# A change to a kernel

A Trainium2 kernel in raw Bass. Each change is traced through the code before it is run; then its result is given, and at the end why.

## The inputs

From the reference program:

~~~python
D_MODEL = 1024
BATCH = 1
SEQ = 256
DEPTH = 1
HEAD_DIM = 64
W_BR = D_MODEL // 2
N_BRANCH = 3
H_A = W_BR // HEAD_DIM
MOBA_BLOCK = 256
MOBA_TOPK = 3
MOBA_QCHUNK = 32
DIL_PAIRS = ((128, 1), (512, 4), (2048, 16))
N_DIL = len(DIL_PAIRS)
H_B = W_BR // HEAD_DIM
DIL_QCHUNK = 64
H_C = W_BR // HEAD_DIM
KV_C = 2
SWA_WINDOW = 128
N_BUCKETS = 32
REL_MAX_DIST = 2048
H_TOT = H_A + N_DIL * H_B + H_C
OFF_A = 0
OFF_B = H_A
OFF_C = H_A + N_DIL * H_B
EPS = 1e-6
NEG_INF = -1e30
SPLIT_SIZES = ([W_BR] * 4
               + [N_DIL * W_BR] * 3 + [W_BR]
               + [W_BR, KV_C * HEAD_DIM, KV_C * HEAD_DIM, W_BR]
               + [N_BRANCH * D_MODEL])
C_IN = int(sum(SPLIT_SIZES))
SPLIT_POINTS = [int(v) for v in np.cumsum(SPLIT_SIZES)[:-1]]
D_MIX = D_MODEL
ATTN_HEADS = (D_MIX // 2) // HEAD_DIM
ATTN_DIM = ATTN_HEADS * HEAD_DIM
CONV_DIM = D_MIX - ATTN_DIM
CONV_K = 3
IDX_HEADS = 8
IDX_DIM = 64
IDX_SCALE = (IDX_DIM ** -0.5) * (IDX_HEADS ** -0.5)
def setup_inputs(seed=0):
    out = dict(first_inputs(seed))
    for name, value in second_inputs(seed + 1).items():
        if name != "x":
            out[name + "_2"] = value
    return out
def setup_inputs(seed=0):
    import zlib
    import numpy as np
    out = dict(_drawn_inputs(seed))
    spreads = {}
    factors = {'ln_g': 3.984,
     'qk_g': 5.259,
     'sinks': 56.136,
     'norm1_g_2': 8.825,
     'q_norm_g_2': 64.0,
     'k_norm_g_2': 64.0,
     'kidx_norm_g_2': 48.888,
     'norm2_g_2': 8.0,
     'w_router_2': 3.931,
     'router_bias_2': 8.0,
     'w1_2': 3.971,
     'w3_2': 3.718,
     'w2_2': 3.7,
     'ws1_2': 3.541,
     'ws3_2': 3.36,
     'ws2_2': 3.353}
    for name, (base, spread) in spreads.items():
        noise = np.random.default_rng([zlib.crc32(name.encode()), seed]).standard_normal(out[name].shape)
        drawn = base * np.exp(spread * noise) if base else spread * noise
        out[name] = __import__('jax').numpy.asarray(drawn.astype(out[name].dtype))
    for name, factor in factors.items():
        out[name] = (out[name] * factor).astype(out[name].dtype)
    return out
~~~

## The kernel

This version passes the check below. Parts that the changes do not touch are left out, as marked.

~~~python
import math
import numpy as np
import concourse.bass as bass
from concourse import mybir
from contextlib import ExitStack
F32 = mybir.dt.float32
F32R = mybir.dt.float32r
I32 = mybir.dt.int32
ALU = mybir.AluOpType
ACT = mybir.ActivationFunctionType
AX = mybir.AxisListType
P = 128
TOK = 256
NT = TOK // P
DM = 1024
KT = DM // P
HD = 64
W_BR = 512
WK = W_BR // P
EPS = 1e-6
NEG = -1e30
TAKEN = -3e38
N_EXP = 64
ED = 256
FT = ED // P
TOP_KEYS = 64
TOPK_STEPS = 1 + 2 * TOP_KEYS // 8 + 2
SCALE = HD ** -0.5
IDX_SCALE = (64 ** -0.5) * (8 ** -0.5)
ROUTED = 2.5
NREL = 383
NREL_PAD = 384
CH = 512
N_ADA = 6 * DM // CH
C_ID, C_CAUS, C_FREQ, C_TRI, C_IOTA, C_THR_ROW = 0, 128, 384, 392, 520, 648
C_COL, C_EXP, C_THR, C_N = 776, 777, 778, 779
FAR = 1000.0
CHUNKS = (
# ... lines 39 to 48 left out
N_QP, N_KP = 20, 18
V_COLS = 512 + 1536 + 128
def units_of(n):
    b, h = n // 8, n % 8
    if b == 0:
        return [(h // 2, h // 2, h % 2, 64 * h, h)]
    if b == 1:
        return [(4 + 4 * g + h // 2, 4 + 4 * g + h // 2, h % 2, 512 + 512 * g + 64 * h, 8 + 8 * g + h)
                for g in range(3)]
    return [(16 + h // 2, 16 + h // 4, h % 2, 2048 + 64 * (h // 4), 32 + h)]
FILL = [3] * 4 + [2] * 4 + [2, 1, 2] + [2, 2, 2, 1, 1] + [0, 2, 1, 1, 1, 1, 1, 0]
SUMS = {n: 4 for n in range(1, 11)} | {16: 8}
POOL_SPLIT = ("w_in_2", 5)
SPLIT_OF = {"proj": "w_in", "out1": "w_out", "proj2": "w_in_2", "out2": "w_out_2"}
PIECES = KT // 2
# ... lines 64 to 79 left out
    for it in steps:
        if it[0] in SPLIT_OF and (SPLIT_OF[it[0]], it[1]) not in jobs:
            jobs.append((SPLIT_OF[it[0]], it[1]))
    s = []
    for it in steps:
# ... lines 85 to 89 left out
        if it[0] not in SPLIT_OF and it[0] != "branch":
# ... lines 91 to 93 left out
        if (it[0] in SPLIT_OF and it[-1] == NT - 1 and not last_gate) or (it[0] == "branch" and it[2:] == (1, 1)):
# ... lines 95 to 104 left out
def make_schedule():
    s = [("start",)]
    groups = fill_groups()
    def take(k):
        for _ in range(k):
            if groups:
                s.extend(groups.pop(0))
# ... lines 112 to 114 left out
    def modulation(k):
        for _ in range(k):
            if ada:
                _, c, part = ada.pop(0)
                s.append(("ada", c, part))
                if part == 2 and c:
                    s.append(("ada_out", c - 1))
# ... lines 122 to 162 left out
    s.append(("turn2", 1))
    for n in range(24, 32, 2):
        s += [("score", n), ("score", n + 1), ("score_rest", n), ("score_rest", n + 1)]
        if n > 24:
            s += [("flip", n - 2), ("flip", n - 1)]
        take(1)
        if n > 24:
            s += [("value", n - 2), ("value", n - 1)]
    s += [("flip", 30), ("flip", 31), ("value", 30), ("value", 31), ("mix_conv",), ("turn_branch", 3)]
    s.extend(("out2", hf, t) for hf in range(2) for t in range(NT))
    s.append(("norm", 1))
    s.append(("router",))
    return with_splits(s)
SCHEDULE = make_schedule()
RING = 2
JOBS, JOB = [], {}
LAST_STEP, FIRST_AT, LAST_AT = {}, {}, {}
def weights_used(it):
    if it[0] == "split":
        return it[1], it[2]
    return {"ada": ("w_ada", it[1]), "branch": ("w_branch", it[1])}[it[0]] if it[0] in ("ada", "branch") else None
# ... lines 184 to 194 left out
SPLITS = [k for k in JOBS if k[0] not in ("w_ada", "w_branch")]
# ... lines 196 to 198 left out
RING_OFFSET = -JOB["shared_up",] % RING
BANKED = [it for it in SCHEDULE if it[0] in SPLIT_OF or it[0] == "branch"]
RESULTS = [it[1:] if it[0] == "drain" else it for it in SCHEDULE if it[0] not in SPLIT_OF and it[0] != "branch"]
USE = {it: n for n, it in enumerate(BANKED)}
HEADS = [it[1] for it in SCHEDULE if it[0] == "score"]
UNITS = [(n, g) for n in HEADS for g in range(len(units_of(n)) if n < 24 else 1)]
UNIT = {ng: u for u, ng in enumerate(UNITS)}
N_BIAS = sum(n < 24 for n, _ in UNITS)
BIAS_SLOTS = 5
LAST_USE = {(SPLIT_OF[it[0]], it[1]): n for n, it in enumerate(BANKED) if it[0] in SPLIT_OF}
ROPE_ROWS = ((16, 25), (0, 16))
TURNED_ROWS = ((2, 3), (0, 1))
TURNS = []
# ... lines 212 to 222 left out
TURN = {it: n for n, it in enumerate(TURNS)}
NORMED = [it for it in BANKED if (it[0] == "proj" and CHUNKS[it[1]][0] in ("q", "k", "kv"))
          or (it[0] == "proj2" and CHUNKS2[it[1]][0] in ("q2", "k2", "kiwi"))]
NTH_NORM = {it: n for n, it in enumerate(NORMED)}
GATED = [it for it in BANKED if it[0] == "proj" and CHUNKS[it[1]][0] == "silu"]
NTH_GATE = {it: n for n, it in enumerate(GATED)}
SIGMOIDS = [it for it in BANKED if it[0] == "proj" and CHUNKS[it[1]][0] == "gate"]
BRANCHED = [it for it in BANKED if it[0] == "branch"]
BODY = 4
UP, DOWN = 2 * KT * ED, FT * DM
N_SMALL = 15
N_LATE = 6
NV = 2 * N_EXP
MAX_WORK = N_EXP + TOK * 8 // (P + 1)
def build(nc, a, out):
    ctx = ExitStack()
    with ctx:
        def sb(name, shape, dt=F32, stack=ctx):
            return stack.enter_context(nc.sbuf_tensor(name, shape, dt))
        sems = {}
        def S(name):
            if name not in sems:
                sems[name] = ctx.enter_context(nc.semaphore(name))
            return sems[name]
        ctx.enter_context(nc.allow_non_contiguous_dma(reason="small vectors onto partitions"))
        rel_dram = nc.dram_tensor("rel_rows", (40, NREL_PAD), F32, kind="Internal").ap()
        place_rows = nc.dram_tensor("place_rows", (NV, TOK), F32, kind="Internal").ap()
        place_cols = nc.dram_tensor("place_cols", (P, NV, 3 * NT), F32, kind="Internal").ap()
        h2_rows = nc.dram_tensor("h2_rows", (TOK, DM), F32, kind="Internal").ap()
# ... lines 252 to 268 left out
        qn = sb("qn", [P, 2, CH])
# ... lines 270 to 275 left out
        L = sb("logits", [P, 2, 3, 386], F32, attention)
        PT = sb("probsT", [P, 2, 3, 384], F32, attention)
# ... lines 278 to 286 left out
        V = sb("V", [P, NT, V_COLS], F32, first)
        O = sb("O", [P, 2, NT, W_BR], F32, first)
        OT = sb("OT", [P, WK, TOK], F32, first)
        G = sb("merged", [P, NT, DM], F32, first)
# ... lines 291 to 342 left out
        R = sb("rows2", [P, NT, 26, HD], F32, mixer)
        rt = sb("rope_tmp", [P, 4, 25, 8], F32, mixer)
        wi = sb("wi", [P, NT, 8], F32, mixer)
# ... lines 346 to 370 left out
        bank = [ctx.enter_context(nc.psum_tensor(f"bank{i}", [P, 512], F32)) for i in range(8)]
        proj_b, score_b, flip_b, value_b, turn_b = bank[0:2], bank[2:4], bank[4:6], bank[6], bank[7]
        wide_b = [turn_b, score_b[0]]
        acc_b, up_b, y_b = bank[0:4], bank[4:6], bank[6:8]
        hidden_b, turned_b = bank[4], bank[5]
        gather_b = [y_b[0], y_b[1], hidden_b, turned_b]
        block = ctx.enter_context(nc.Block())
# ... lines 378 to 391 left out
        def split_kind(name, arg):
            w = {"w_in": CHUNKS, "w_in_2": CHUNKS2}[name][arg][2] if name in ("w_in", "w_in_2") else CH
            return {CH: "k8", 256: "kv", 72: "kiwi"}[w], w
        def raw_up(buf, kh, m):
            return buf[:, UP // 2 * m:UP // 2 * (m + 1)].rearrange("p (k n) -> p k n", k=KT)[:, 4 * kh:4 * kh + 4, :]
        def logits_of(n):
            h = n - 24
            return L[:, n % 2] if n < 24 else L[:, h % 2, h // 2 % 2:h // 2 % 2 + 1]
        def bank_taken(eng, n):
            eng.wait_ge(S(f"bank_free_{n % 2}"), n // 2 + 1)
        def job_ready(eng, j):
            eng.wait_ge(S(f"ring_loaded_{j % RING}"), 16 * (2 if JOBS[j][0] == "shared_up" else 1)
                        + 16 * sum(1 for i in range(j % RING, j, RING)))
        @block.sync
        def _(sp):
            d_rows = "(p k) n -> p k n"
            def load(j):
                kind, arg = JOBS[j][0], JOBS[j][1:]
                done = S(f"ring_loaded_{j % RING}")
                if j >= RING:
# ... lines 412 to 414 left out
                    elif last[0] == "branch":
                        sp.wait_ge(S("bank_full"), USE[last] + 1)
                    elif last[0] == "split":
                        sp.wait_ge(S("w_lo"), PIECES * (SPLITS.index(last[1:3]) + 1))
# ... lines 419 to 479 left out
            def load_columns(i, r):
                v = sp.value_load(work[0:1, bass.ds(i + 1 + NV, 1)], min_val=0, max_val=NV - 1)
                sp.dma_start(col4[:, r, :].unsqueeze(1), place_cols[:, bass.ds(v, 1), :]).then_inc(S(f"columns_loaded_{r}"), 16)
            def load_entry(i, r):
                e = sp.value_load(work[0:1, bass.ds(i + 1, 1)], min_val=0, max_val=N_EXP - 1)
                for m, name in enumerate(("w1_2", "w3_2")):
                    src = a[name][0].rearrange("e (p k) n -> p e (k n)", k=KT)[:, bass.ds(e, 1), :]
                    sp.dma_start(raw[:, 1 - r % 2][:, UP // 2 * m:UP // 2 * (m + 1)].unsqueeze(1), src)\
                      .then_inc(S(f"up_loaded_{r}"), 16)
                src = a["w2_2"][0].rearrange("e (p f) n -> p e (f n)", f=FT)[:, bass.ds(e, 1), :]
                sp.dma_start(raw[:, 1 - r % 2][:, UP:].unsqueeze(1), src).then_inc(S(f"down_loaded_{r}"), 16)
                v = sp.value_load(work[0:1, bass.ds(i + 1 + NV, 1)], min_val=0, max_val=NV - 1)
                sp.dma_start(row4[:, r, :], place_rows[bass.ds(v, 1), :].to_broadcast([P, TOK])).then_inc(S(f"row_loaded_{r}"), 16)
                load_columns(i + 2, (r + 2) % BODY)
# ... lines 494 to 517 left out
            def inverse_root(width, count, ready, nth, done):
                gp.wait_ge(S(ready), nth)
                gp.tensor_scalar(msum[:, 0:width], msum[:, 0:width], 1.0 / count, EPS, ALU.mult, ALU.add)\
                  .then_inc(S("mean_eps"), 1)
                inverse_root.n += 1
                gp.wait_ge(S("mean_eps"), inverse_root.n)
                gp.tensor_tensor(rstd[:, 0:width], msum[:, 0:width], half_neg[:, 0:width], ALU.pow)\
                  .then_inc(S(done), 1)
# ... lines 526 to 571 left out
            def make_pick(i, r, loads):
                gp.wait_ge(S("consts_loaded"), 16)
                gp.wait_ge(S(f"columns_loaded_{r}"), 16 * loads)
                if not (isinstance(i, int) and i < 2):
                    gp.wait_ge(S("tokens_product"), i - 1)
                gp.sem_inc(S("picks_begun"), 1)
                for t in range(NT):
                    gp.tensor_scalar(pick[:, r % 2, t, :], consts[:, C_IOTA:C_IOTA + P], col4[:, r, t:t + 1], None, ALU.is_equal)\
                      .then_inc(S("pick_ready"), 1)
            def gather_rows(i, r):
                gp.wait_ge(S("h2_stored"), 16 * NT)
                gp.wait_ge(S("tokens_ready"), i + 1)
                if not (isinstance(i, int) and i < 2):
                    gp.wait_ge(S("rows_turned_in_1"), i - 1)
                gp.sem_inc(S("gathers_begun"), 1)
                gp.indirect_dma_start(out=xg[:, r % 2, :], out_offset=None, in_=h2_rows,
                                      in_offset=bass.IndirectOffsetOnAxis(ap=tok[:, r, 0:1], axis=0))\
                  .then_inc(S(f"rows_gathered_{r}"), 16)
# ... lines 590 to 609 left out
        def _(act):
            def x_square(x, t, nth):
                if nth >= 1:
                    act.wait_ge(S("x_rstd"), nth)
                    act.wait_ge(S("x_scaled"), nth)
                act.activation(spare[:, 0:DM], x[:, t, :], ACT.Square, accum_out=msum[:, 0:1]).then_inc(S("x_squared"), 1)
            def round_turned_x(it):
                for t in range(NT):
                    for q in range(2):
                        n = 2 * t + q
                        act.wait_ge(S("turn_free"), TURN[it + (t, q)] + 1)
                        act.activation(a_parts[0][:, 4 * q:4 * q + 4, t * P:(t + 1) * P],
                                       turned_x[n % 2].rearrange("p (b n) -> p b n", b=4), ACT.Copy)\
                           .then_inc(S("a_hi"), 1)
# ... lines 624 to 626 left out
            for it in RESULTS:
# ... lines 628 to 661 left out
                if it[0] in ("proj", "proj2"):
# ... lines 663 to 665 left out
                    if it in NTH_NORM:
# ... lines 667 to 669 left out
                        if m >= 1:
                            act.wait_ge(S("head_sums"), m)
                        act.activation(sq[:, 0:w], ps[:, 0:w], ACT.Square).then_inc(S("squared"), 1)
                    if kind in ("v", "v2", "xc"):
                        t = it[2]
                        o = {"v": lambda: V[:, t, dst:dst + 512], "v2": lambda: V2[:, t, :],
                             "xc": lambda: xcT[:, 2 * t:2 * t + 2, :].rearrange("p c n -> p (c n)")}[kind]()
                        act.wait_ge(S("bank_full"), n + 1)
                        act.activation(o, ps[:, :], ACT.Copy).then_inc(S(f"bank_free_{n % 2}"), 1)
                    if kind in ("silu", "gate"):
                        act.wait_ge(S("bank_full"), n + 1)
                        if kind == "gate":
# ... lines 682 to 684 left out
                            act.activation(gates[:, m % 2, :], ps[:, :], ACT.Tanh, scale=0.5)\
                               .then_inc(S(f"bank_free_{n % 2}"), 1)
                        else:
                            m = NTH_GATE[it]
                            if m >= 1:
                                bank_taken(act, USE[GATED[m - 1]])
                            act.activation(egate[:, :], ps[:, :], ACT.Tanh, scale=0.5).then_inc(S("gate_tanh"), 1)
                if it[0] == "turn":
                    k = TURN[it]
# ... lines 694 to 707 left out
                if it[0] == "turn_branch":
                    i = it[1]
                    dst = OT if i < 3 else a_parts[0][:, WK:2 * WK, :]
                    for t in range(NT):
                        k = TURN[it + (t,)]
                        act.wait_ge(S("turned"), k + 1)
                        if i in (1, 2) and t == 0:
                            act.wait_ge(S("bank_full"), USE[("branch", i - 1, 1, 1)] + 1)
                        act.activation(dst[:, :, t * P:(t + 1) * P],
                                       turn_b[:, :].rearrange("p (b n) -> p b n", b=4), ACT.Copy,
                                       scale=0.5 if i < 3 else 1.0).then_inc(S("turn_free" if i < 3 else "a_hi"), 1)
                if it[0] == "turn_merged":
                    for t in range(NT):
                        for q in range(2):
                            act.wait_ge(S("turned"), TURN[it + (t, q)] + 1)
                            act.activation(a_parts[0][:, 4 * q:4 * q + 4, t * P:(t + 1) * P],
                                           wide_b[q][:, :].rearrange("p (b n) -> p b n", b=4), ACT.Copy, scale=0.5)\
                               .then_inc(S("a_hi"), 1)
                if it[0] == "turn2":
                    for g in TURNED_ROWS[it[1]]:
                        for t in range(NT):
                            act.wait_ge(S("turned"), TURN[it + (g, t)] + 1)
                            nb = 4 if g < 3 else 1
                            act.activation(T2[:, 4 * g:4 * g + nb, t * P:(t + 1) * P],
                                           turn_b[:, 0:P * nb].rearrange("p (b n) -> p b n", b=nb), ACT.Copy,
                                           scale=SCALE if g == 0 else 1.0).then_inc(S("turn_free"), 1)
                if it[0] == "angles":
                    act.wait_ge(S("angles_ready"), 1)
# ... lines 736 to 753 left out
                if it[0] == "flip":
# ... lines 755 to 757 left out
                    for g in range(ng):
                        u = UNIT[n, g]
                        act.wait_ge(S("flipped"), u + 1)
                        if i >= 2:
                            act.wait_ge(S("value_product"), 2 * (i - 1))
                        act.activation(PT[:, i % 2, g, :], flip_b[u % 2][:, 0:384], ACT.Copy).then_inc(S("probsT"), 1)
                if it[0] == "router":
                    act.wait_ge(S("router_args"), 2)
                    act.activation(rexp[:, :, :, :], rarg[:, :, :, :], ACT.Exp).then_inc(S("router_exp"), 1)
            for t in range(NT):
                for q in range(2):
                    act.wait_ge(S("h2_turned"), 2 * t + q + 1)
                    act.activation(h2[:, t, q * CH:(q + 1) * CH], bank[2 * t + q][:, :], ACT.Copy).then_inc(S("h2_copied"), 1)
            for f in range(FT):
                act.wait_ge(S(f"shared_up_{f}"), 1)
                act.activation(hs[:, f, :], up_b[f][:, 0:TOK], ACT.Silu).then_inc(S(f"shared_silu_{f}"), 1)
            def round_rows(i):
                for q in range(2):
                    act.wait_ge(S(f"rows_turned_in_{q}"), i + 1)
                    act.activation(xe_hi[:, 4 * q:4 * q + 4, :], y_b[q][:, :].rearrange("p (b n) -> p b n", b=4), ACT.Copy)\
                       .then_inc(S(f"x_hi_ready_{q}"), 1)
            def round_up_weights(r, kh, m):
                act.activation(up_hi[:, r % 2, 4 * kh:4 * kh + 4, m, :], raw_up(raw[:, 1 - r % 2, :], kh, m), ACT.Copy)\
                   .then_inc(S("up_hi"), 1)
# ... lines 782 to 814 left out
        def _(dve):
            n_scaled = 0
            def x_scale(x, t):
                nonlocal n_scaled
                dve.wait_ge(S("x_rstd"), n_scaled + 1)
                dve.tensor_scalar(xn, x[:, t, :], rstd[:, 0:1], None, ALU.mult).then_inc(S("x_scaled"), 1)
                n_scaled += 1
            def bc(ap2, n):
                return ap2.unsqueeze(2).to_broadcast([ap2.shape[0], ap2.shape[1], n])
            n_gt = 0
            for it in RESULTS:
# ... lines 826 to 835 left out
                    def rest_of_x(n):
                        t, q = n // 2, n % 2
                        dve.wait_ge(S("a_hi"), (0 if kind0 == "start" else 8) + n + 1)
                        sl = (slice(None), slice(4 * q, 4 * q + 4), slice(t * P, (t + 1) * P))
                        dve.tensor_tensor(a_parts[1][sl], turned_x[n % 2].rearrange("p (b n) -> p b n", b=4),
                                          a_parts[0][sl].bitcast(F32), ALU.subtract).then_inc(S("a_lo"), 1)
# ... lines 842 to 905 left out
                if it == ("turn_branch", 3):
                    for t in range(NT):
                        dve.wait_ge(S("a_hi"), 14 + t + 1)
                        sl = (slice(None), slice(WK, 2 * WK), slice(t * P, (t + 1) * P))
                        dve.tensor_tensor(a_parts[1][sl], turn_b[:, :].rearrange("p (b n) -> p b n", b=4),
                                          a_parts[0][sl].bitcast(F32), ALU.subtract).then_inc(S("turn_free"), 1)
                if kind0 in ("proj", "proj2"):
                    n, t = USE[it], it[2]
# ... lines 914 to 916 left out
                    if it in NTH_NORM:
# ... lines 918 to 922 left out
                        dve.tensor_reduce(msum[:, 0:nh], sq[:, 0:nh * HD].rearrange("p (h d) -> p h d", d=HD),
                                          AX.X, ALU.add).then_inc(S("head_sums"), 1)
                        dve.wait_ge(S("head_rstd"), m + 1)
                        heads = ps[:, 0:nh * HD].rearrange("p (h d) -> p h d", d=HD)
                        r8 = bc(rstd[:, 0:nh], HD)
                        if kind in ("q", "k"):
                            if m >= 2:
                                dve.wait_ge(S("turned"), TURN[("turn",) + NORMED[m - 2][1:]] + 1)
                            dve.tensor_tensor(qn[:, m % 2, :].rearrange("p (h d) -> p h d", d=HD), heads, r8, ALU.mult)\
                               .then_inc(free, 1)
                        elif kind == "kv":
                            dve.wait_ge(S("turned"), TURN[("turn",) + NORMED[m - 2][1:]] + 1)
                            o = qn[:, m % 2, 0:256].rearrange("p (g c d) -> p g c d", g=2, c=2)
                            for c in range(2):
                                dve.tensor_tensor(o[:, :, c, :], heads, r8, ALU.mult).then_inc(S("kv_step"), 1)
                            dve.tensor_copy(V[:, t, 2048:2176], ps[:, 128:256]).then_inc(free, 1)
                        else:
                            gi = {"q2": 0, "k2": 1, "kiwi": 2}[kind]
                            o = R[:, t, dst:dst + nh, :]
                            dve.tensor_tensor(o, heads, r8, ALU.mult).then_inc(S("r2_step"), 1)
                            n_gt += 1
                            dve.wait_ge(S("r2_step"), n_gt)
                            gains = g2[:, gi:gi + 1, :].to_broadcast([P, nh, HD])
                            if kind == "kiwi":
                                dve.tensor_copy(wi[:, t, :], ps[:, 64:72]).then_inc(S("wi_ready"), 1)
                            dve.tensor_tensor(o, o, gains, ALU.mult).then_inc(free, 1)
                    elif kind in ("v", "v2", "xc"):
                        pass
                    elif kind == "qi":
                        dve.wait_ge(S("bank_full"), n + 1)
                        dve.tensor_copy(R[:, t, dst:dst + 8, :], ps[:, :].rearrange("p (h d) -> p h d", d=HD))\
                           .then_inc(free, 1)
                    elif kind == "gate":
                        pass
                    elif kind == "silu":
                        dve.wait_ge(S("gate_tanh"), NTH_GATE[it] + 1)
                        if dst == 2:
                            dve.wait_ge(S("turned"), TURN["turn_branch", 0, t] + 1)
                        dve.scalar_tensor_tensor(out=O[:, dst % 2, t, :], in0=egate[:, :], scalar=1.0, in1=ps[:, :],
                                                 op0=ALU.add, op1=ALU.mult).then_inc(free, 1)
                    else:
                        v = ps[:, :].rearrange("p (c n) -> p c n", c=2)
# ... lines 965 to 1049 left out
                        dve.tensor_tensor(o, o, turn_b[:, :], ALU.add).then_inc(S("turn_free"), 1)
# ... lines 1051 to 1056 left out
                if kind0 in ("score", "score_rest"):
# ... lines 1058 to 1062 left out
                    for g in range(0 if kind0 == "score" else 2, min(2, ng) if kind0 == "score" else ng):
# ... lines 1064 to 1075 left out
                        ps = score_b[u % 2]
                        dve.tensor_tensor(buf[:, g, 0:P], ps[:, 0:P], add[0], ALU.add).then_inc(S("logits_half"), 1)
                        dve.tensor_tensor(buf[:, g, P + 1:3 * P + 1], ps[:, P:3 * P], add[1], ALU.add)\
                           .then_inc(S("logits"), 1)
                if kind0 == "score_rest":
                    if sink:
                        h = n - 16
                        for t in range(NT):
                            at = (P, 3 * P + 1)[t]
                            dve.tensor_copy(buf[:, 0, at:at + 1], sinks[:, h:h + 1]).then_inc(S("sink_set"), 1)
                        dve.wait_ge(S("sink_set"), 2 * h + 2)
                    dve.wait_ge(S("logits"), UNIT[n, ng - 1] + 1)
                    if i >= 2:
                        dve.wait_ge(S("probs"), 2 * i - 2)
                    for t in range(NT):
                        lo, w = (0, P + sink) if t == 0 else (P + 1, 2 * P + sink)
                        dve.tensor_reduce(nmax[:, i % 4, t:t + 1], buf[:, 0:ng, lo:lo + w],
                                          AX.XY, ALU.max, negate=True).then_inc(S("maxed"), 1)
                if kind0 == "flip":
                    i = HEADS.index(it[1])
                    dve.wait_ge(S("probs"), 2 * i + 2)
                    if i >= 2:
                        dve.wait_ge(S("valued"), 2 * i - 2)
                    dve.reciprocal(rden[:, i % 4, :], den[:, i % 4, :]).then_inc(S("rden_ready"), 1)
                if kind0 == "value":
                    n = it[1]
                    i = HEADS.index(n)
                    dve.wait_ge(S("rden_ready"), i + 1)
                    for t in range(NT):
                        dve.wait_ge(S("value_product"), 2 * i + 2)
                        ps = value_b[:, 128 * (i % 2) + 64 * t:128 * (i % 2) + 64 * t + 64]
                        if n < 24:
                            o = O[:, n // 8 % 2, t, HD * (n % 8):HD * (n % 8) + HD]
                            if n % 8 == 0 and t == 0:
                                c = [k for k, ch in enumerate(CHUNKS) if ch[0] == "silu"][n // 8]
                                bank_taken(dve, USE["proj", c, 1])
                            dve.scalar_tensor_tensor(out=o, in0=ps, scalar=rden[:, i % 4, t:t + 1], in1=o,
                                                     op0=ALU.mult, op1=ALU.mult).then_inc(S("valued"), 1)
                        else:
                            o = O2[:, t, HD * (n - 24):HD * (n - 24) + HD]
                            dve.tensor_scalar(o, ps, rden[:, i % 4, t:t + 1], None, ALU.mult).then_inc(S("valued"), 1)
                if kind0 in ("angles", "rope"):
                    step = S(kind0 + "_step")
                    k = 6 * NT if it == ("rope", 1) else 0
                    def chain(ins):
                        nonlocal k
                        ins.then_inc(step, 1)
                        k += 1
                        dve.wait_ge(step, k)
# ... lines 1125 to 1147 left out
                if kind0 == "rope":
                    dve.wait_ge(S("trig_ready"), 1)
                    r0, r1 = ROPE_ROWS[it[1]]
                    nr = r1 - r0
                    for t in range(NT):
                        bank_taken(dve, USE["proj2", (1, 3)[it[1]], t])
                    for t in range(NT):
                        lo, hi = R[:, t, r0:r1, 0:8], R[:, t, r0:r1, 8:16]
                        cos = trig[:, t, 0:1, :].to_broadcast([P, nr, 8])
# ... lines 1157 to 1165 left out
                if kind0 == "index":
                    h = it[1]
                    dve.wait_ge(S("relu_done"), h + 1)
                    dve.wait_ge(S("wi_ready"), 2)
                    for t, (lo, w) in enumerate(((0, P), (P, 2 * P))):
                        o = score[:, lo:lo + w]
# ... lines 1172 to 1182 left out
                    def chain(ins):
                        nonlocal k
                        ins.then_inc(step, 1)
                        k += 1
                        dve.wait_ge(step, k)
# ... lines 1188 to 1205 left out
                    def chain(ins):
                        nonlocal k
                        ins.then_inc(step, 1)
                        k += 1
                        dve.wait_ge(step, k)
# ... lines 1211 to 1265 left out
            def take_tokens(i, r):
                dve.wait_ge(S("tokens_product"), i + 1)
                dve.tensor_copy(gcol[:, r, :], hidden_b[:, 0:1]).then_inc(S("gates_ready"), 1)
                dve.tensor_copy(tok[:, r, :], hidden_b[:, 1:2]).then_inc(S("tokens_ready"), 1)
            def rest_of_rows(i):
                for q in range(2):
                    dve.wait_ge(S(f"x_hi_ready_{q}"), i + 1)
                    sl = slice(4 * q, 4 * q + 4)
                    dve.tensor_tensor(xe_lo[:, sl, :], y_b[q][:, :].rearrange("p (b n) -> p b n", b=4),
                                      xe_hi[:, sl, :].bitcast(F32), ALU.subtract).then_inc(S(f"x_lo_ready_{q}"), 1)
            def rest_of_up_weights(i, r, kh, m):
                dve.wait_ge(S("up_hi"), 4 * i + 2 * kh + m + 1)
                dve.tensor_tensor(up_lo[:, r % 2, 4 * kh:4 * kh + 4, m, :], raw_up(raw[:, 1 - r % 2, :], kh, m),
                                  up_hi[:, r % 2, 4 * kh:4 * kh + 4, m, :].bitcast(F32), ALU.subtract)\
                   .then_inc(S("up_lo"), 1)
# ... lines 1281 to 1324 left out
        def _(pe):
            PASSES = ((0, 0), (0, 1), (1, 0))
            def turn_bank(k):
                if k >= 1:
                    pe.wait_ge(S("turn_free"), k)
            def wide_bank(k, n):
                if k >= 1 and (n == 0 or k >= 2):
                    pe.wait_ge(S("turn_free"), k if n == 0 else k - 1)
            def use_bank(n):
                if n >= 2:
                    bank_taken(pe, n - 2)
                return proj_b[n % 2]
            for it in SCHEDULE:
# ... lines 1338 to 1389 left out
                if kind0 == "branch":
# ... lines 1391 to 1394 left out
                    if hf == 0 and t == 0:
                        job_ready(pe, j)
                        pe.wait_ge(S("turn_free"), TURN["turn_branch", i, 1] + 1)
                    wv = view(j, "k4")
                    for k in range(WK):
# ... lines 1400 to 1402 left out
                if kind0 == "turn":
                    _, c, t = it
                    k = TURN[it]
                    m = NTH_NORM["proj", c, t]
                    bank_taken(pe, USE["proj", c, t])
                    turn_bank(k)
                    nb = 2 if CHUNKS[c][0] == "kv" else 4
                    for b in range(nb):
                        mm = pe.transpose(turn_b[:, b * P:(b + 1) * P], qn[:, m % 2, b * P:(b + 1) * P], ident)
                    mm.then_inc(S("turned"), 1)
                if kind0 == "turn_branch":
                    i = it[1]
                    pe.wait_ge(S("valued"), 2 * (8 * i + 8))
                    for t in range(NT):
                        turn_bank(TURN[it + (t,)])
                        for b in range(4):
                            src = O[:, i % 2, t, b * P:(b + 1) * P] if i < 3 else O2[:, t, b * P:(b + 1) * P]
                            mm = pe.transpose(turn_b[:, b * P:(b + 1) * P], src, ident)
                        mm.then_inc(S("turned"), 1)
                if kind0 == "turn_merged":
                    bank_taken(pe, USE["branch", 2, 1, 0])
                    bank_taken(pe, USE["branch", 2, 1, 1])
                    for t in range(NT):
                        for q in range(2):
                            n = 2 * t + q
                            wide_bank(TURN[it + (t, q)], n)
                            for b in range(4):
                                k = 4 * q + b
                                mm = pe.transpose(wide_b[n % 2][:, b * P:(b + 1) * P], G[:, t, k * P:(k + 1) * P], ident)
                            mm.then_inc(S("turned"), 1)
                if kind0 == "turn2":
                    pe.wait_ge(S("rows_ready"), NT * (it[1] + 1))
                    for g in TURNED_ROWS[it[1]]:
                        for t in range(NT):
                            turn_bank(TURN[it + (g, t)])
                            for b in range(4 if g < 3 else 1):
                                r0 = 8 * g + 2 * b
                                mm = pe.transpose(turn_b[:, b * P:(b + 1) * P],
                                                  R[:, t, r0:r0 + 2, :].rearrange("p h d -> p (h d)"), ident)
                            mm.then_inc(S("turned"), 1)
                if kind0 == "ada_out":
                    c = it[1]
# ... lines 1445 to 1450 left out
                    else:
                        for k in range(KT):
                            mm = pe.matmul(turn_b[HD * hf:HD * hf + HD, k:k + 1], acc[:, k:CH:KT], ones[:, 0:1],
                                           start=True, stop=True)
                    mm.then_inc(S("turned"), 1)
                if kind0 in ("score", "score_rest"):
                    n = it[1]
# ... lines 1458 to 1490 left out
                if kind0 == "flip":
                    n = it[1]
                    i = HEADS.index(n)
                    for g in range(len(units_of(n)) if n < 24 else 1):
                        u = UNIT[n, g]
                        pe.wait_ge(S("probs"), 2 * i + 2)
                        if u >= 2:
                            pe.wait_ge(S("probsT"), u - 1)
                        for b, lo in enumerate((0, P + 1, 2 * P + 1)):
                            mm = pe.transpose(flip_b[u % 2][:, b * P:(b + 1) * P], logits_of(n)[:, g, lo:lo + P], ident)
                        mm.then_inc(S("flipped"), 1)
                if kind0 == "value":
                    n = it[1]
                    i = HEADS.index(n)
                    ng = len(units_of(n)) if n < 24 else 1
                    pe.wait_ge(S("probsT"), UNIT[n, ng - 1] + 1)
                    if n in (0, 8, 16):
                        c = {0: 2, 8: 12, 16: 15}[n]
# ... lines 1509 to 1511 left out
                    if n == 24:
                        bank_taken(pe, USE["proj2", 4, 1])
                    if i >= 1:
                        pe.wait_ge(S("valued"), 2 * i)
                    for t in range(NT):
                        o = value_b[:, 128 * (i % 2) + 64 * t:128 * (i % 2) + 64 * t + 64]
                        parts = [(g, kb) for g in range(ng) for kb in range(t + 1)]
                        for z, (g, kb) in enumerate(parts):
                            v = V[:, kb, units_of(n)[g][3]:units_of(n)[g][3] + HD] if n < 24 \
                                else V2[:, kb, HD * (n - 24):HD * (n - 24) + HD]
                            lo = 0 if t == 0 else P + P * kb
                            mm = pe.matmul(o, PT[:, i % 2, g, lo:lo + P], v, start=(z == 0), stop=(z == len(parts) - 1))
                        mm.then_inc(S("value_product"), 1)
                if kind0 == "router":
                    pe.wait_ge(S("turn_free"), TURN["norm", 1, 1, 1] + 1)
                    pe.wait_ge(S("late_loaded"), 16 * N_LATE)
                    for t in range(NT):
# ... lines 1529 to 1532 left out
            def up(w1, w3, f):
                for m, w in enumerate((w1, w3)):
                    for k in range(KT):
                        mm = pe.matmul(up_b[f][:, m * TOK:(m + 1) * TOK], w[:, k, f:ED:FT], xT[:, k, :],
                                       start=(k == 0), stop=(k == KT - 1))
                mm.then_inc(S(f"shared_up_{f}"), 1)
            def down(w2, f, first_of_all):
                for t in range(NT):
                    for hf in range(2):
                        mm = pe.matmul(acc_b[2 * t + hf][:, :], hT[:, f, t * P:(t + 1) * P], w2[:, f, hf * CH:hf * CH + CH],
                                       start=first_of_all, stop=False, skip_group_check=True)
                return mm
# ... lines 1545 to 1584 left out
            def find_tokens(i, r):
                pe.wait_ge(S("pick_ready"), NT * i + NT)
                for t in range(NT):
                    mm = pe.matmul(hidden_b[:, 0:2], pick[:, r % 2, t, :], col4[:, r, NT + 2 * t:NT + 2 * t + 2],
                                   start=(t == 0), stop=(t == 1))
                mm.then_inc(S("tokens_product"), 1)
            def turn_rows(r, loads):
                pe.wait_ge(S(f"rows_gathered_{r}"), 16 * loads)
                for q in range(2):
                    for b in range(4):
                        k = 4 * q + b
                        mm = pe.transpose(y_b[q][:, b * P:(b + 1) * P], xg[:, r % 2, k * P:(k + 1) * P], ident)
                    mm.then_inc(S(f"rows_turned_in_{q}"), 1)
            def scatter(hf, n):
                pe.wait_ge(S(f"y_lo_{hf}"), n)
                for t in range(NT):
                    for part in (y_hi, y_lo):
                        mm = pe.matmul(acc_b[2 * t + hf][:, :], put[:, t * P:(t + 1) * P],
                                       part[:, hf * CH:hf * CH + CH], start=False, stop=False, skip_group_check=True)
                return mm
            DOWN_PASSES = [(f, 0, z) for f in range(FT) for z in range(2)] + [(f, 1, 0) for f in range(FT)]
# ... lines 1606 to 1660 left out
def rel_bucket(dist):
    dist = np.maximum(dist, 0)
    ratio = (np.log(np.maximum(dist, 1).astype(np.float32) / np.float32(16)) / np.float32(math.log(2048 / 16)))
    large = np.minimum(16 + (ratio * np.float32(16)).astype(np.int32), 31)
    return np.where(dist < 16, dist, large)
# ... lines 1666 to 1689 left out
_INS = ["x", "ln_g", "w_in", "qk_g", "sinks", "w_branch", "w_out", "rel_bias", "c_2", "positions_2", "norm1_g_2",
        "norm2_g_2", "w_ada_2", "b_ada_2", "w_in_2", "conv_w_2", "q_norm_g_2", "k_norm_g_2", "kidx_norm_g_2",
        "w_out_2", "w_router_2", "router_bias_2", "w1_2", "w3_2", "w2_2", "ws1_2", "ws3_2", "ws2_2"]
def kernel(**inputs):
# ... lines 1694 to 1699 left out
    for name, value in given.items():
        v = np.ascontiguousarray(value)
        arrays[f"in_{name}_dram"] = v
        args[name] = nc.dram_tensor(f"in_{name}_dram", v.shape, mybir.dt.from_np(v.dtype), kind="ExternalInput").ap()
    out = nc.dram_tensor("out_0_dram", (1, TOK, DM), F32, kind="ExternalOutput").ap()
# ... lines 1705 to 1708 left out
~~~

## The check

Each version is built for the chip and then run in the instruction-level simulator with its race detector on. The run must end, and the outputs must be finite and agree with the reference within bounds. A version can fail by a data race, a semaphore race, a deadlock, NaN or inf, wrong values, a read of memory that it has not written, or a refusal by the build. The simulator fills memory that was never written with NaN and refuses most reads of bytes that still belong to an earlier tile.

## Change 1, to the kernel above

~~~diff
--- before.py
+++ after.py
@@ -163,12 +163,12 @@
     s.append(("turn2", 1))
     for n in range(24, 32, 2):
         s += [("score", n), ("score", n + 1), ("score_rest", n), ("score_rest", n + 1)]
+        if n > 26:
+            s += [("value", n - 4), ("value", n - 3)]
         if n > 24:
             s += [("flip", n - 2), ("flip", n - 1)]
         take(1)
-        if n > 24:
-            s += [("value", n - 2), ("value", n - 1)]
-    s += [("flip", 30), ("flip", 31), ("value", 30), ("value", 31), ("mix_conv",), ("turn_branch", 3)]
+    s += [("flip", 30), ("flip", 31)] + [("value", n) for n in range(28, 32)] + [("mix_conv",), ("turn_branch", 3)]
     s.extend(("out2", hf, t) for hf in range(2) for t in range(NT))
     s.append(("norm", 1))
     s.append(("router",))
@@ -371,6 +371,7 @@
         bank = [ctx.enter_context(nc.psum_tensor(f"bank{i}", [P, 512], F32)) for i in range(8)]
         proj_b, score_b, flip_b, value_b, turn_b = bank[0:2], bank[2:4], bank[4:6], bank[6], bank[7]
         wide_b = [turn_b, score_b[0]]
+        rows_b = [turn_b, value_b]
         acc_b, up_b, y_b = bank[0:4], bank[4:6], bank[6:8]
         hidden_b, turned_b = bank[4], bank[5]
         gather_b = [y_b[0], y_b[1], hidden_b, turned_b]
@@ -397,6 +398,12 @@
         def logits_of(n):
             h = n - 24
             return L[:, n % 2] if n < 24 else L[:, h % 2, h // 2 % 2:h // 2 % 2 + 1]
+        def value_of(n, t):
+            at = 128 * (n % 2) + 64 * t
+            return (value_b if n < 24 else rows_b[1 - n % 2])[:, at:at + 64]
+        def probsT_of(n):
+            h = n - 24
+            return PT[:, n % 2] if n < 24 else PT[:, h % 2, h // 2 % 2:h // 2 % 2 + 1]
         def bank_taken(eng, n):
             eng.wait_ge(S(f"bank_free_{n % 2}"), n // 2 + 1)
         def job_ready(eng, j):
@@ -670,6 +677,26 @@
                         if m >= 1:
                             act.wait_ge(S("head_sums"), m)
                         act.activation(sq[:, 0:w], ps[:, 0:w], ACT.Square).then_inc(S("squared"), 1)
+                        t = it[2]
+                        if kind in ("q", "k", "kv") and m >= 2:
+                            act.wait_ge(S("turned"), TURN[("turn",) + NORMED[m - 2][1:]] + 1)
+                        if kind in ("q", "k"):
+                            act.activation(qn[:, m % 2, :], ps[:, :], ACT.Copy).then_inc(S("rows_copied"), 1)
+                        elif kind == "kv":
+                            act.activation(qn[:, m % 2, 256:384], ps[:, 0:128], ACT.Copy).then_inc(S("rows_copied"), 1)
+                            act.activation(V[:, t, 2048:2176], ps[:, 128:256], ACT.Copy).then_inc(S("v_copied"), 1)
+                        else:
+                            nh = w // HD
+                            act.activation(R[:, t, dst:dst + nh, :], ps[:, 0:w].rearrange("p (h d) -> p h d", d=HD), ACT.Copy)\
+                               .then_inc(S("rows_copied"), 1)
+                            if kind == "kiwi":
+                                act.activation(wi[:, t, :], ps[:, 64:72], ACT.Copy).then_inc(S("wi_ready"), 1)
+                        act.wait_ge(S("rows_copied"), m + 1)
+                        if kind == "kv":
+                            act.wait_ge(S("v_copied"), t + 1)
+                        if kind == "kiwi":
+                            act.wait_ge(S("wi_ready"), t + 1)
+                        act.sem_inc(S(f"bank_free_{n % 2}"), 1)
                     if kind in ("v", "v2", "xc"):
                         t = it[2]
                         o = {"v": lambda: V[:, t, dst:dst + 512], "v2": lambda: V2[:, t, :],
@@ -729,7 +756,7 @@
                             act.wait_ge(S("turned"), TURN[it + (g, t)] + 1)
                             nb = 4 if g < 3 else 1
                             act.activation(T2[:, 4 * g:4 * g + nb, t * P:(t + 1) * P],
-                                           turn_b[:, 0:P * nb].rearrange("p (b n) -> p b n", b=nb), ACT.Copy,
+                                           rows_b[t][:, 0:P * nb].rearrange("p (b n) -> p b n", b=nb), ACT.Copy,
                                            scale=SCALE if g == 0 else 1.0).then_inc(S("turn_free"), 1)
                 if it[0] == "angles":
                     act.wait_ge(S("angles_ready"), 1)
@@ -759,8 +786,8 @@
                         u = UNIT[n, g]
                         act.wait_ge(S("flipped"), u + 1)
                         if i >= 2:
-                            act.wait_ge(S("value_product"), 2 * (i - 1))
-                        act.activation(PT[:, i % 2, g, :], flip_b[u % 2][:, 0:384], ACT.Copy).then_inc(S("probsT"), 1)
+                            act.wait_ge(S("value_product"), 2 * (i - 1) if n < 24 else max(48, 2 * (i - 3)))
+                        act.activation(probsT_of(n)[:, g, :], flip_b[u % 2][:, 0:384], ACT.Copy).then_inc(S("probsT"), 1)
                 if it[0] == "router":
                     act.wait_ge(S("router_args"), 2)
                     act.activation(rexp[:, :, :, :], rarg[:, :, :, :], ACT.Exp).then_inc(S("router_exp"), 1)
@@ -923,29 +950,24 @@
                         dve.tensor_reduce(msum[:, 0:nh], sq[:, 0:nh * HD].rearrange("p (h d) -> p h d", d=HD),
                                           AX.X, ALU.add).then_inc(S("head_sums"), 1)
                         dve.wait_ge(S("head_rstd"), m + 1)
-                        heads = ps[:, 0:nh * HD].rearrange("p (h d) -> p h d", d=HD)
                         r8 = bc(rstd[:, 0:nh], HD)
+                        dve.wait_ge(S("rows_copied"), m + 1)
                         if kind in ("q", "k"):
-                            if m >= 2:
-                                dve.wait_ge(S("turned"), TURN[("turn",) + NORMED[m - 2][1:]] + 1)
-                            dve.tensor_tensor(qn[:, m % 2, :].rearrange("p (h d) -> p h d", d=HD), heads, r8, ALU.mult)\
-                               .then_inc(free, 1)
+                            o = qn[:, m % 2, :].rearrange("p (h d) -> p h d", d=HD)
+                            dve.tensor_tensor(o, o, r8, ALU.mult).then_inc(S("normed"), 1)
                         elif kind == "kv":
-                            dve.wait_ge(S("turned"), TURN[("turn",) + NORMED[m - 2][1:]] + 1)
                             o = qn[:, m % 2, 0:256].rearrange("p (g c d) -> p g c d", g=2, c=2)
-                            for c in range(2):
-                                dve.tensor_tensor(o[:, :, c, :], heads, r8, ALU.mult).then_inc(S("kv_step"), 1)
-                            dve.tensor_copy(V[:, t, 2048:2176], ps[:, 128:256]).then_inc(free, 1)
+                            heads = qn[:, m % 2, 256:384].rearrange("p (h d) -> p h d", d=HD)
+                            dve.tensor_tensor(o[:, :, 0, :], heads, r8, ALU.mult).then_inc(S("kv_step"), 1)
+                            dve.tensor_tensor(o[:, :, 1, :], heads, r8, ALU.mult).then_inc(S("normed"), 1)
                         else:
                             gi = {"q2": 0, "k2": 1, "kiwi": 2}[kind]
                             o = R[:, t, dst:dst + nh, :]
-                            dve.tensor_tensor(o, heads, r8, ALU.mult).then_inc(S("r2_step"), 1)
+                            dve.tensor_tensor(o, o, r8, ALU.mult).then_inc(S("r2_step"), 1)
                             n_gt += 1
                             dve.wait_ge(S("r2_step"), n_gt)
                             gains = g2[:, gi:gi + 1, :].to_broadcast([P, nh, HD])
-                            if kind == "kiwi":
-                                dve.tensor_copy(wi[:, t, :], ps[:, 64:72]).then_inc(S("wi_ready"), 1)
-                            dve.tensor_tensor(o, o, gains, ALU.mult).then_inc(free, 1)
+                            dve.tensor_tensor(o, o, gains, ALU.mult).then_inc(S("normed"), 1)
                     elif kind in ("v", "v2", "xc"):
                         pass
                     elif kind == "qi":
@@ -1094,8 +1116,8 @@
                 if kind0 == "flip":
                     i = HEADS.index(it[1])
                     dve.wait_ge(S("probs"), 2 * i + 2)
-                    if i >= 2:
-                        dve.wait_ge(S("valued"), 2 * i - 2)
+                    if i >= 4:
+                        dve.wait_ge(S("valued"), 2 * i - 6)
                     dve.reciprocal(rden[:, i % 4, :], den[:, i % 4, :]).then_inc(S("rden_ready"), 1)
                 if kind0 == "value":
                     n = it[1]
@@ -1103,7 +1125,7 @@
                     dve.wait_ge(S("rden_ready"), i + 1)
                     for t in range(NT):
                         dve.wait_ge(S("value_product"), 2 * i + 2)
-                        ps = value_b[:, 128 * (i % 2) + 64 * t:128 * (i % 2) + 64 * t + 64]
+                        ps = value_of(n, t)
                         if n < 24:
                             o = O[:, n // 8 % 2, t, HD * (n % 8):HD * (n % 8) + HD]
                             if n % 8 == 0 and t == 0:
@@ -1149,8 +1171,10 @@
                     dve.wait_ge(S("trig_ready"), 1)
                     r0, r1 = ROPE_ROWS[it[1]]
                     nr = r1 - r0
-                    for t in range(NT):
-                        bank_taken(dve, USE["proj2", (1, 3)[it[1]], t])
+                    dve.wait_ge(S("normed"), NTH_NORM["proj2", (1, 3)[it[1]], 1] + 1)
+                    if it[1] == 0:
+                        for t in range(NT):
+                            bank_taken(dve, USE["proj2", 0, t])
                     for t in range(NT):
                         lo, hi = R[:, t, r0:r1, 0:8], R[:, t, r0:r1, 8:16]
                         cos = trig[:, t, 0:1, :].to_broadcast([P, nr, 8])
@@ -1404,7 +1428,7 @@
                     _, c, t = it
                     k = TURN[it]
                     m = NTH_NORM["proj", c, t]
-                    bank_taken(pe, USE["proj", c, t])
+                    pe.wait_ge(S("normed"), m + 1)
                     turn_bank(k)
                     nb = 2 if CHUNKS[c][0] == "kv" else 4
                     for b in range(nb):
@@ -1432,12 +1456,12 @@
                             mm.then_inc(S("turned"), 1)
                 if kind0 == "turn2":
                     pe.wait_ge(S("rows_ready"), NT * (it[1] + 1))
-                    for g in TURNED_ROWS[it[1]]:
+                    for z, g in enumerate(TURNED_ROWS[it[1]]):
                         for t in range(NT):
-                            turn_bank(TURN[it + (g, t)])
+                            wide_bank(TURN[it + (g, t)], 2 * z + t)
                             for b in range(4 if g < 3 else 1):
                                 r0 = 8 * g + 2 * b
-                                mm = pe.transpose(turn_b[:, b * P:(b + 1) * P],
+                                mm = pe.transpose(rows_b[t][:, b * P:(b + 1) * P],
                                                   R[:, t, r0:r0 + 2, :].rearrange("p h d -> p (h d)"), ident)
                             mm.then_inc(S("turned"), 1)
                 if kind0 == "ada_out":
@@ -1512,15 +1536,17 @@
                     if n == 24:
                         bank_taken(pe, USE["proj2", 4, 1])
                     if i >= 1:
-                        pe.wait_ge(S("valued"), 2 * i)
-                    for t in range(NT):
-                        o = value_b[:, 128 * (i % 2) + 64 * t:128 * (i % 2) + 64 * t + 64]
+                        pe.wait_ge(S("valued"), 2 * i if n < 25 else 2 * i - 2)
+                    if n == 25:
+                        pe.wait_ge(S("turn_free"), TURN["turn2", 1, 1, 1] + 1)
+                    for t in range(NT):
+                        o = value_of(n, t)
                         parts = [(g, kb) for g in range(ng) for kb in range(t + 1)]
                         for z, (g, kb) in enumerate(parts):
                             v = V[:, kb, units_of(n)[g][3]:units_of(n)[g][3] + HD] if n < 24 \
                                 else V2[:, kb, HD * (n - 24):HD * (n - 24) + HD]
                             lo = 0 if t == 0 else P + P * kb
-                            mm = pe.matmul(o, PT[:, i % 2, g, lo:lo + P], v, start=(z == 0), stop=(z == len(parts) - 1))
+                            mm = pe.matmul(o, probsT_of(n)[:, g, lo:lo + P], v, start=(z == 0), stop=(z == len(parts) - 1))
                         mm.then_inc(S("value_product"), 1)
                 if kind0 == "router":
                     pe.wait_ge(S("turn_free"), TURN["norm", 1, 1, 1] + 1)
~~~

### Trace

1. The hunks in order.
- Schedule: values 24..31 come one pair later; flips and `take(1)` stay.
- `rows_b = [turn_b, value_b]`, so banks 7 and 6.
- `value_of`, `probsT_of`: new slots in PSUM and PT.
- ACT normed branch: copies to `qn`, `R`, `V`, `wi`; semaphores `rows_copied`, `v_copied`, `wi_ready`; `sem_inc` on `bank_free`.
- ACT turn2 reads `rows_b[t]`.
- ACT flip: a new `value_product` threshold and slot.
- DVE normed branch: works in SBUF and increments `normed`.
- DVE flip: the `valued` threshold becomes 2i-6.
- DVE value: `value_of`.
- DVE rope: waits on `normed`, plus chunk 0's banks.
- PE turn waits `normed`; PE turn2 uses `wide_bank`; PE value gets new waits and slots.

2. Schedule by hand. Scores 24,25; scores 26,27 then flips 24,25; scores 28,29, values 24,25, flips 26,27; scores 30,31, values 26,27, flips 28,29; flips 30,31; values 28..31. Value 24 follows two `take(1)` calls, as before; value 26 follows three. The V2 chunk wait at n=24 therefore sees the same fill groups. `with_splits` and `fill_groups` are partly left out, so split placement cannot be checked.

3. PT slots. With heads in natural order, i = n. That order is suggested by `2 * (8 * i + 8)` in turn_branch, but the schedule for heads below 24 is unprinted. For n<24, `n % 2` replaces `i % 2`, equal in that order. For n>=24 four slots exist: 24→(0,0), 25→(1,0), 26→(0,1), 27→(1,1), 28→(0,0). Does flip 28 overwrite 24 early? ACT waits max(48, 2*25)=50, and value 24 brings `value_product` to 50. Flip 24 waits 48, all earlier values. Flip 27: max(48,48)=48. Flip 31 waits 56, which value 27 supplies. PT has three groups; indices 0 and 1 fit.

4. Can these thresholds lock? PE flip 30 needs `probsT` of unit 28, whose ACT copy needs 50; value 24 is earlier on PE. PE flip 31 needs the copy of 29, which needs 52, from value 25, also earlier. Nothing is circular here.

5. Value banks. For n>=24, even n use bank 6 columns 0..127, odd n bank 7 columns 128..255. Value 25 waits `valued` 48; value 26 waits 50, so DVE has finished 24; value 27 waits 52, so 25 is read; value 31 waits 60, so 29 is read. DVE waits `value_product` 2i+2, so it reads after both t products of a head. While PE writes 25 in bank 7, DVE reads 24 in bank 6. The Trainium skill's PSUM page makes two engines on one bank and quadrant a collision; these are different banks.

6. Bank 6 is now also filled by turn2, t=1. Who protects it at value 24, since the explicit `turn_free` wait is only at n=25? Value 24 waits `probsT >= UNIT[24,0]+1`, an increment on an ACT copy later in ACT's order than the turn2 copies; the skill gives ScalarE a strict FIFO. Scores 24 also consume T2 groups 0 and 1, though their wait is unprinted. The last turn2 copy is therefore ordered before value 24. At n=25 the wait names turn2,1,(1,1), the last group of `TURNED_ROWS[1]`.

7. Can turn2 overwrite a value still being read in bank 6? proj2 rows require the first block's output, hence `turn_branch` 2 on PE, which waits `valued` 48. All 24 heads are read by then. Other bank-6 uses in the left-out parts are unknown.

8. `wide_bank` in turn2, k0 first. n=0 waits `turn_free` k0; n=1 waits k0; n=2 waits k0+1, so the bank 7 copy is done; n=3 waits k0+2, so the bank 6 copy is done. `2*z+t` has parity t and matches `rows_b[t]`. The next turn user waits for its full index through `turn_bank`. `turn_branch` 3 also waits `valued` 64, so value 31 has left bank 7.

9. rden. Flip i rewrites `i % 4`, last read by value i-4; `valued` 2(i-4)+2 = 2i-6. Flip 28 waits 50; value 24 on DVE came before. Value 28 reads slot 0 before any further flip. Right count, no lock.

10. Normed rows. ACT writes `qn[m%2]` after `turned` of m-2, so PE has read the old contents. DVE waits `rows_copied` m+1; each m increments it exactly once, in q/k, kv and else. In-place multiply: same values as PSUM times rstd, since Copy into F32 changes nothing. For kv, heads sit in columns 256:384 of the same slot, the output in 0:256, disjoint; ACT returns to that slot only after `turned` m. `normed` fires once per m, at the second kv product. The first product is earlier on the same in-order engine. PE's `normed >= m+1` covers it.

11. Bank release. Square and copies are ACT's, and DVE no longer touches ps. `sem_inc` is sequencer-only, and the PSUM page warns that such an increment is no completion signal; here waits on `rows_copied`, `v_copied` t+1 or `wi_ready` t+1 precede it, and those are increments on the copies. `v_copied` gets one per t, `wi_ready` likewise. The square precedes the copy in the FIFO. Use n+2 of the bank starts only after `bank_free` n//2+1, so increments stay ordered.

12. Who used `bank_free` as a sign that DVE had finished? PE turn now has `normed`; rope waits `normed` of chunk 1 or 3 at t=1, covering earlier normed chunks cumulatively. Rope 0 covers rows 16:25, including a qi copy by DVE, and gets chunk 0's banks. This fits qi=0, kiwi=1, but CHUNKS2 is left out. V's kv columns are complete before release, as value 16 needs. DVE index still waits `wi_ready` 2.

13. R and wi are now written by ACT. R's memory may be reused from the first stack; ACT writes after `bank_full` of proj2, whose data derive from all of the first block. The gains multiply still waits `r2_step`.

14. A new cycle through ACT's wait on `turned` m-2? PE's turn m-2 needs `normed` m-1, whose ACT copy is earlier, and `turn_free` from the preceding turn, copied by ACT when that is a `turn` step. It would lock if ACT met the drain of m before the turn of m-3. Turn placement is left out; the printed lines show no such order. The square waits `bank_full` n+1 and `head_sums` m, the latter from the previous item.

15. Operands: ScalarE reads PSUM and writes SBUF F32, legal; DVE's new operands are all SBUF, and both start at partition 0. The PE outputs of 64 columns stay in one bank.

16. Weighing. Every printed count closes. The riskiest new access is turn2's use of bank 6 before value 24, closed by `pe.wait_ge(S("probsT"), UNIT[n, ng - 1] + 1)` behind ACT's FIFO. The remaining risk is ACT's `turned` wait in unseen schedule order, a possible deadlock. A pass is expected.

Verdict before the run: it passes the check (chance of passing: 74 in 100).

### Result

The version passed the check.

## Why change 1 passed

A near version deadlocked:

~~~text
DeadlockException: Deadlock detected!
simulate(): machine quiescent with 26 timeline(s) still parked — deadlock:
  core 0 I-2083: parked on SemWait { wait: SyncWait { sync_type: semaphore, id: 176, ant_name: Some("turned"), wait_mode: sem_ge_imm, wait_value: Some(59), wait_reg: None }, receive_overhead_ns: 8 }
  core 0 I-237: parked on SemWait { wait: SyncWait { sync_type: semaphore, id: 104, ant_name: Some("w_lo"), wait_mode: sem_ge_imm, wait_value: Some(140), wait_reg: None }, receive_overhead_ns: 0 }
[cut]
~~~

From that version to this one:

~~~diff
--- before.py
+++ after.py
@@ -1117,6 +1117,6 @@
                     i = HEADS.index(it[1])
                     dve.wait_ge(S("probs"), 2 * i + 2)
-                    if i >= 2:
-                        dve.wait_ge(S("valued"), 2 * i - 2)
+                    if i >= 4:
+                        dve.wait_ge(S("valued"), 2 * i - 6)
                     dve.reciprocal(rden[:, i % 4, :], den[:, i % 4, :]).then_inc(S("rden_ready"), 1)
                 if kind0 == "value":
~~~

The change holds most narrowly at the DVE flip wait. The schedule now ends `s += [("flip", 30), ("flip", 31)] + [("value", n) for n in range(28, 32)]`, so when DVE meets flip 30 only values 24 to 27 lie behind it and `valued` can be at most 2·28 = 56. The new `dve.wait_ge(S("valued"), 2 * i - 6)` asks 54 for flip 30 and 56 for flip 31. Both are met, the second exactly. It still protects `rden[:, i % 4, :]`, because 2i−6 means that head i−4, the slot's last reader, is finished.

The near version kept `2 * i - 2`. Flips 26 to 29 ask 50, 52, 54 and 56, all met. Flip 30 asks 58, which only value 28 can give, and DVE runs value 28 after that flip. DVE waits on its own later work. PE then stops at value 30, which needs 58, before `turn_branch` 3. The printed `turned` 59 wait is likely ACT at that later turn, and `w_lo` 140 likely a weight load held behind it. The visible message does not show the `valued` wait. The rule comes from the code: where an engine waits on a semaphore that it alone increments, the wait may count only increments whose instructions precede it.

On a chip. No chip run of this version is shown, and a pass in the simulator leaves that open.

The trace in hindsight. The forecast was right. Step 9 decided it, with the bound 2i−6 and its reason, but it tested only flip 28; flips 30 and 31, asking 54 and 56 against 56 available, went uncounted, and the closing step named bank 6 as riskiest instead.
False: step 1, "values 24..31 come one pair later": 24 to 29 move, while 30 and 31 still follow flips 30 and 31. Step 9, "Value 28 reads slot 0 before any further flip": flips 29, 30 and 31 come between, writing slots 1, 2 and 3.
Steps 2, 3, 6, 7, 12, 13 and 14 rest partly on left-out lines or a guess. The pass settles, for the simulator, the doubt on ACT's `turned` wait in step 14 and on the split placement in step 2.

To carry over. When a software pipeline is deepened by moving consumers later in an engine's order, recount each reuse wait on that engine for the last trips, and check that its threshold is reached by work ahead of it and still covers the slot's last reader.
